# A change to a kernel

A Trainium2 kernel in Tile. Each change is traced through the code before it is run; then its result is given, and at the end why.

## The inputs

From the reference program:

~~~python
D_MODEL = 1024
BATCH = 1
SEQ = 1024
DEPTH = 1
DEC_BATCH = 8
DEC_SEQ = 1
PAST_LEN = 4096
PAGE_SIZE = 128
N_HEADS_A = 8
HEAD_DIM_A = 64
D_ATTN = N_HEADS_A * HEAD_DIM_A
DILATED_PATTERNS = ((128, 1), (512, 4), (2048, 16))
MAX_WINDOW = 2048
NUM_BUCKETS = 32
MAX_DISTANCE = 2048
N_HEADS_B = 16
HEAD_DIM_B = 64
D_INNER = N_HEADS_B * HEAD_DIM_B
N_SSM_GROUPS = 2
HEADS_PER_GROUP = N_HEADS_B // N_SSM_GROUPS
D_STATE = 128
CONV_WIDTH = 4
SSD_CHUNK = 128
D_XBC = D_INNER + 2 * N_SSM_GROUPS * D_STATE
D_MIX = D_ATTN + D_INNER
D_IN_PROJ = 3 * D_ATTN + D_INNER + D_XBC + N_HEADS_B
N_MEM = 256
N_HEADS_X = 4
HEAD_DIM_X = D_MODEL // N_HEADS_X
D_FF = ((8 * D_MODEL // 3 + 127) // 128) * 128
EPS = 1e-6
NEG_INF = -1e30
kernel_name = "hymba_dilated_ssd_macaron_step"
~~~

The reference program's inputs, by name, type and shape:

~~~text
x_prompt: float32 [1, 1024, 1024]
x_sample: float32 [8, 1, 1024]
cache_win_k: float32 [1, 8, 2048, 8, 64]
cache_win_v: float32 [1, 8, 2048, 8, 64]
cache_conv: float32 [1, 8, 3, 1536]
state_ssm: float32 [1, 8, 16, 64, 128]
cache_mem_k: float32 [1, 8, 256, 4, 256]
cache_mem_v: float32 [1, 8, 256, 4, 256]
mem_prompt: float32 [1, 256, 1024]
rel_bias: float32 [32, 8]
g_ffn1: float32 [1, 1024]
w1_gate: float32 [1, 1024, 2816]
w1_up: float32 [1, 1024, 2816]
w1_down: float32 [1, 2816, 1024]
g_mix: float32 [1, 1024]
w_in: float32 [1, 1024, 4112]
conv_w: float32 [1, 4, 1536]
conv_b: float32 [1, 1536]
dt_bias: float32 [1, 16]
a_log: float32 [1, 16]
d_skip: float32 [1, 16]
g_ssm: float32 [1, 1024]
w_out: float32 [1, 1536, 1024]
g_mem: float32 [1, 1024]
w_ck: float32 [1, 1024, 1024]
w_cv: float32 [1, 1024, 1024]
g_cross: float32 [1, 1024]
w_cq: float32 [1, 1024, 1024]
w_co: float32 [1, 1024, 1024]
g_ffn2: float32 [1, 1024]
w2_gate: float32 [1, 1024, 2816]
w2_up: float32 [1, 1024, 2816]
w2_down: float32 [1, 2816, 1024]
g_final: float32 [1024]
~~~

## The kernel

This version passes the check below. Parts that the changes do not touch are left out, as marked.

~~~python
import math
from contextlib import ExitStack, nullcontext
import numpy as np
import concourse.bass as bass
import concourse.tile as tile
from concourse import mybir
from concourse._compat import with_exitstack
F32 = mybir.dt.float32
F32R = mybir.dt.float32r
I32 = mybir.dt.int32
AF = mybir.ActivationFunctionType
OP = mybir.AluOpType
# ... lines 13 to 16 left out
T = SEQ + NDEC
DM = 1024
DFF = 2816
KD = DM // 128
EPS = 1e-6
NEG = -1e30
TGS = ((0, 344), (344, 344), (688, 344))
NTT = SEQ // 128
PA = 388
GR = ((0, PA), (PA, PA), (2 * PA, T - 2 * PA))
# ... lines 27 to 29 left out
FACTOR_ENG = "PPPPDDPPPPPPDP"
# ... lines 31 to 38 left out
def _shape_constants():
# ... lines 40 to 43 left out
    one = (np.arange(32)[:, None] == _bucket(d)[None]) & (c > 0)[None]
# ... lines 45 to 50 left out
    row = np.arange(128)
# ... lines 52 to 58 left out
def tile_step(ctx, tc, a, o):
# ... lines 60 to 67 left out
    st = {}
    def phase(es, side="left", **pools):
        for key, bufs in pools.items():
            st["n"] = st.get("n", 0) + 1
            st[key] = es.enter_context(tc.tile_pool(name=f"{key}{st['n']}", bufs=bufs, side=side, reuse_waits="tile"))
# ... lines 73 to 75 left out
        tag, bufs = (("x1", 4), ("x1", 4), ("x2", 2), ("x3", 2))[k // 2]
# ... lines 77 to 83 left out
    sq_, acc_, g1_, u1_ = ring("tu", 4, PA), ring("ts", 3, PA), ring("tg", 2, PA), ring("tv", 2, 344)
    ip = sq_(128).bitcast(I32)
    nc.gpsimd.iota(ip, pattern=[[1, 128]], base=0, channel_multiplier=-1)
    ident = cp.tile([128, 128], F32, name="ident")
    nc.vector.tensor_scalar(ident, ip, 0.0, None, op0=OP.is_equal)
    triu = cp.tile([128, 128], F32, name="triu")
    nc.vector.tensor_scalar(triu, ip, 0.0, None, op0=OP.is_ge)
    one_d = cp.tile([128, 1], F32, name="one_d")
    nc.vector.memset(one_d, 1.0 / DM)
    one_g = cp.tile([128, 1], F32, name="one_g")
    nc.vector.memset(one_g, 1.0 / 512)
# ... lines 95 to 97 left out
    def PT(name="pt"):
        return pp.tile([128, 4, 128], F32, name=name, tag="t", bufs=2)
    def PO(name="po"):
        return pp.tile([128, 512], F32, name=name, tag="o", bufs=1)
    pair = ExitStack()
    def banks(shape, bufs):
        pair.close()
        st["n"] = st.get("n", 0) + 1
        st["pair"] = pair.enter_context(tc.tile_pool(name=f"pair{st['n']}", bufs=bufs, space=PSUM, reuse_waits="tile"))
        st["shape"], st["bufs"] = shape, bufs
# ... lines 108 to 110 left out
    banks((128, 512), 2)
    flat = lambda p: p.rearrange("p a b -> p (a b)")
    cols = {name: i * 8 for i, name in enumerate(ROWS[:6])}
    cols["g_final"] = 108
    vin = sq_(128)[:116]
    nc.scalar.dma_start(vin, a["rows"])
    gv = cp.tile([128, 116], F32, name="gv")
    pv = PT("pv")
    nc.tensor.transpose(pv[:, 0, :116], vin, ident[:116, :116])
# ... lines 120 to 123 left out
    def rstd(out, ms):
        pn, n = out.shape
        v, y, w = (cp.tile([128, 12], F32, name=nm, tag=nm, bufs=4)[:pn, :n] for nm in ("rs_v", "rs_y", "rs_w"))
        nc.vector.tensor_scalar(v, ms, EPS, None, op0=OP.add)
        nc.vector.tensor_scalar(w.bitcast(I32), v.bitcast(I32), 1, None, op0=OP.logical_shift_right)
        nc.vector.tensor_scalar(y.bitcast(I32), w.bitcast(I32), -1.0, float(0x5f3759df), op0=OP.mult, op1=OP.add)
        for i in range(3):
# ... lines 131 to 137 stand in the diff
        pf = flat(PT("prow"))
        for j in range(parts):
            q = min(j * w, n - w)
# ... lines 141 to 150 stand in the diff
    def norm(g, **kw):
        return {"g": g, "xh": [A(f"xh{k}") for k in range(KD)], "xl": [A(f"xl{k}") for k in range(KD)], **kw}
    def nstat(N, x, k, ti, eng=nc.gpsimd):
        t0, n = N["groups"][ti]
        s = slice(t0, t0 + n)
        acc = N["acc"][ti]
        q = N["sq"](n) if k else acc
        nc.scalar.activation(q, x[k][:, s], AF.Square)
# ... lines 159 to 165 stand in the diff
        nc.vector.scalar_tensor_tensor(l, x[k][:, s], g, h.bitcast(F32), op0=OP.mult, op1=OP.subtract)
    def wt(name, dt):
        return wp.tile([128, 1024], dt, name=name, tag="w", bufs=4)
    def wload(src, dve=0, dst=None):
        raw = wp.tile([128, 1040], F32, name="wr", tag="wr", bufs=2)
# ... lines 171 to 175 left out
        hi, lo = dst or (wt(nm, F32R) for nm in ("wh", "wl"))
        nc.scalar.copy(hi[:, :w], raw[:, :w])
# ... lines 178 to 192 left out
    P0, P1, R = (slice(t0, t0 + n) for t0, n in GR)
    NR = GR[2][1]
    MATS = ("B11", "B21", "B22", "T2", "T3", "T1", "T4")
    def pair_of(q, name, n):
        return tuple(q.tile([128, n], F32R, name=name + i) for i in "hl")
    def put(dst, src, eng):
        nc.scalar.copy(dst[0], src)
        eng.tensor_sub(dst[1], src, dst[0].bitcast(F32))
    def factors(es, side, F, names):
        phase(es, side, fr=1)
        for nm in names:
            n, w = (KD, NR) if nm == "R" else (KD // 2, PA)
            F[nm] = [pair_of(st["fr"], f"{nm}{k}", w) for k in range(n)]
# ... lines 206 to 232 stand in the diff
            normed(b, x, g, r, k, R)
            put(F["R"][k], b, nc.gpsimd if k % 2 else nc.vector)
    SUMS = {"S1": ("A21", "A22", OP.add), "S2": ("S1", "A11", OP.subtract), "S3": ("A11", "A21", OP.subtract),
            "S4": ("A12", "S2", OP.subtract)}
    def two(n):
        t = wt("fw", F32R)
        return t[:, :n], t[:, n:2 * n]
    def split(hl, src, like=lambda t: t, eng=None):
        hi, lo = like(hl[0]), like(hl[1])
        if not eng:
            st["turn"] = not st.get("turn")
            eng = nc.vector if st["turn"] else nc.gpsimd
        nc.scalar.copy(hi, src)
        eng.tensor_sub(lo, src, hi.bitcast(F32))
# ... lines 247 to 249 left out
        st["load"] = nc.sync.dma_start(t if len(src.shape) == 2 else t.rearrange("p (k c) -> p k c", c=src.shape[2]), src).ins
        return t
    def three(ps, w, j, v, start, stop):
        js = slice(j * 128, (j + 1) * 128)
        for i, (l, m) in enumerate(((w[0], v[0]), (w[0], v[1]), (w[1], v[0]))):
# ... lines 255 to 261 stand in the diff
            if not m:
                return wt("fs", F32)
            if not held:
                held.append(rp.tile([128, T], F32, name="fs", tag="r"))
            return held[0]
        sets = [[PD("fb") for _ in range(3)] + [PO("fb")], [flat(PT("fb")) for _ in range(2)] + [PS("fb"), PS("fb")]]
        cut = lambda p: p[:, :2 * NR].rearrange("p (i t) -> p i t", t=NR)
        sets = [([p[:, :PA] for p in q[:3]], cut(q[3])) for q in sets]
        for bk, _ in sets:
            h = F["B11"][0][0]
            nc.tensor.matmul(bk[1], h[:, :128], h, start=True, stop=True, skip_group_check=True)
        def bank_set():
            st["set"] = not st.get("set")
            return sets[st["set"]]
# ... lines 276 to 280 left out
        def gate_up(m):
            q = m % 2
            t, e, out = {}, {}, []
            def mat(name):
                if not t:
                    g_, u_ = raw_(cols_of(wg, m * 128)), raw_(cols_of(wu, m * 128))
                    t.update(A11=g_[:, :512], A12=g_[:, 512:], A21=u_[:, :512], A22=u_[:, 512:], sums=sums_of(m))
                if name in SUMS:
                    sums = t["sums"]
                    for nm in {"S2": ("S1", "S2"), "S1": ()}.get(name, (name,)):
                        add_up(nm, t, sums[:, :512] if nm in ("S1", "S3") else sums[:, 512:1024])
                return split(two(512), t[name])
            def rest(name, w):
                i = name in ("A21", "A22")
                first, last = name in ("A11", "A21"), name in ("A12", "A22")
                for j in range(4):
                    three(e["rb"][:, int(i)], w, j, F["R"][j + (4 if name in ("A12", "A22") else 0)], first and j == 0, last and j == 3)
            def product(name, b, f, first, late):
                def mm(w):
                    if not e:
                        e["bk"], e["rb"] = bank_set()
                    if name in ("A21", "A22") and not late:
                        rest(name, w)
                    if f:
                        for j in range(4):
                            three(e["bk"][b], w, j, F[f][j], first and j == 0, j == 3)
                    if name in ("A11", "A12") and not late:
                        rest(name, w)
# ... lines 309 to 313 left out
            def rest_end2():
                put(Hd["R"][q], e["hr"], nc.vector)
            def seed():
                nc.scalar.copy(e["bk"][1], e["bk"][0])
            def kept(name, b):
                def ev():
                    e[name] = acc_(PA)
                    nc.scalar.copy(e[name], e["bk"][b])
                return ev
            def silu():
                e["g0"] = g1_(PA)
                nc.scalar.activation(e["g0"], e["bk"][0], AF.Silu)
            def up1():
                e["u1"] = sq_(PA)
                nc.vector.tensor_add(e["u1"], e["bk"][1], e["s1"])
            def gate1():
                e["g1"] = g1_(PA)
                nc.vector.tensor_add(e["g1"], e["bk"][2], e["U2"])
                nc.scalar.activation(e["g1"], e["g1"], AF.Silu)
            def hid1():
                u1 = e["u1"]
                nc.vector.scalar_tensor_tensor(u1, u1, 0.5, e["g1"], op0=OP.mult, op1=OP.mult)
                if Hd["plain"]:
                    put(Hd["B22" if q else "B12"], u1, nc.vector)
                elif q:
                    b12, t1 = Hd["b"]
                    nc.vector.tensor_sub(t1, u1, t1)
                    put(Hd["T2"], t1, nc.vector)
            def hid1b():
                if q and not Hd["plain"]:
                    b12, u1 = Hd["b"][0], e["u1"]
                    put(Hd["B22"], u1, nc.gpsimd)
                    nc.vector.tensor_sub(b12, u1, b12)
                    put(Hd["T3"], b12, nc.gpsimd)
            def hid0():
                u0 = e["u0"] = sq_(PA)
                nc.vector.scalar_tensor_tensor(u0, e["bk"][1], 0.5, e["g0"], op0=OP.mult, op1=OP.mult)
                put(Hd["B21" if q else "B11"], u0, nc.vector)
# ... lines 352 to 354 left out
            def hid0b():
                if not late:
# ... lines 357 to 360 left out
                elif q:
                    nc.vector.tensor_sub(u0, u0, Hd["b"][1])
                    put(Hd["T4"], u0, nc.gpsimd)
                else:
                    nc.vector.tensor_sub(u0, u1, u0)
                    put(Hd["T1"], u0, nc.gpsimd)
                    Hd["b"] = (u1, u0)
            late = m == 0
            for name, b, f, first, evs in (
                    ("A11", 0, "B11", True, (seed,)), ("A12", 0, "B21", False, (silu,)), ("S2", 1, "T2", False, (kept("U2", 1),)),
                    ("S1", 2, "T1", True, (kept("s1", 2),)), ("S3", 1, "T3", False, (up1,)), ("S4", 2, "B22", False, (gate1, hid1, hid1b)),
                    ("A21", None, None, False, ()), ("A22", 1, "T4", False, (hid0 if late else ends, hid0b))):
                if late and name == "A21":
                    continue
# ... lines 375 to 381 stand in the diff
            out, raws = [], []
            twice = lambda t: t.rearrange("p (i c) -> p i c", i=2)
            for c in range(2):
                t, U = {}, []
                def mats(names, c=c, t=t):
                    cs = slice(c * 256, (c + 1) * 256)
                    if not raws:
                        raws.extend(raw_(wd[m * 128:(m + 1) * 128]) for m in (m0, m0 + 1))
                    if not t:
                        wa, wb = (twice(r_)[:, :, cs] for r_ in raws)
                        t.update(A11=wa[:, 0], A21=wa[:, 1], A12=wb[:, 0], A22=wb[:, 1], wa=wa, wb=wb, sums=sums_of(1))
                    if names[0] in SUMS:
                        i = 0 if names[0] == "S1" else 2
                        for j, nm in enumerate(() if i else ("S1", "S2", "S3", "S4")):
                            add_up(nm, t, t["sums"][:, j * 256:(j + 1) * 256])
                        hl = split(two(512), t["sums"][:, i * 256:(i + 2) * 256], eng=nc.gpsimd)
                    else:
                        hl = split(two(512), t["wa" if names[0] == "A11" else "wb"], twice, eng=nc.gpsimd)
                    return [tuple(h[:, i * 256:(i + 1) * 256] for h in hl) for i in range(2)]
                def add(x_, b):
                    nc.vector.tensor_add(x_, x_, b)
                def moved(x_, b):
                    t_ = acc_(PA)
                    nc.scalar.copy(t_, b)
                    nc.gpsimd.tensor_add(x_, x_, t_)
                def first(W, c=c, U=U):
                    for u in range(2):
                        bk, r2 = bank_set()
                        U.append({"b": bk, "x": (x[2 * c + u], x[2 * c + u + 4]), "r": r2, "j": u})
                    for e in U:
                        three(e["b"][0], W[0], e["j"], Hd["B11"], True, True)
                        nc.scalar.copy(e["b"][1], e["b"][0])
# ... lines 414 to 416 left out
                def sums12(W, U=U):
                    for i, b, f, r_ in ((0, 2, "T1", 1), (1, 1, "T2", 0)):
                        for e in U:
                            three(e["b"][b], W[i], e["j"], Hd[f], i == 0, True)
                            add(e["x"][r_][:, P1], e["b"][b])
                def sums34(W, U=U):
                    for i, b, f, r_ in ((1, 2, "B22", 0), (0, 1, "T3", 1)):
                        for e in U:
                            three(e["b"][b], W[i], e["j"], Hd[f], False, True)
                            add(e["x"][r_][:, P1], e["b"][b])
                def final(W, U=U):
                    for i, b, f in ((0, 0, "B21"), (1, 1, "T4")):
                        for e in U:
                            three(e["b"][b], W[i], e["j"], Hd[f], False, True)
                            if i:
                                add(e["x"][1][:, P0], e["b"][1])
                            else:
                                moved(e["x"][0][:, P0], e["b"][0])
                        for e in U:
                            three(e["r"][:, i], W[i], e["j"], Hd["R"][1], False, True)
                            add(e["x"][i][:, R], e["r"][:, i])
                for names, mm in ((("A11", "A21"), first), (("S1", "S2"), sums12), (("S3", "S4"), sums34), (("A12", "A22"), final)):
                    out.append((lambda names=names, mats=mats: mats(names), mm, ()))
            return out
        AHEAD = 1
        def run(units):
            slots, W, left = [], {}, []
# ... lines 444 to 447 left out
            for i in range(-AHEAD, len(slots)):
# ... lines 449 to 456 left out
                todo, left = left, []
# ... lines 458 to 463 left out
            while left:
                todo, left = left, []
# ... lines 466 to 469 left out
        def down_last(m0):
            W = {}
# ... lines 472 to 519 left out
    ph, pr_, sv, sx = ExitStack(), ExitStack(), ExitStack(), ExitStack()
    phase(sv, su=1)
    su = st["tp"] = st["su"]
    F = factors(pr_, "right", {}, MATS[:3] + ("R",))
# ... lines 524 to 573 left out
    def mem_k(m):
        W = queue.pop(0)
# ... lines 576 to 587 left out
    def mem_v(i, ps):
        q4, h = i // 2, i % 2
        W = queue.pop(0)
# ... lines 591 to 609 left out
        tiles = [(t, xin[t].shape[0], xin[t]) for t in range(t0, t1)]
# ... lines 611 to 618 left out
    def prep(k):
        ts = [sq_(PA) for _ in range(4)] if k % 2 else [acc_(PA), acc_(PA), acc_(PA), g1_(PA)]
        b11, b12, b21, b22 = ts
        for b, i, s in ((b11, k, P0), (b12, k, P1), (b21, k + 4, P0), (b22, k + 4, P1)):
            normed(b, x, "g_ffn1", r, i, s)
        eng = lambda i: nc.vector if FACTOR_ENG[i + 7 * (k % 2)] == "D" else nc.gpsimd
# ... lines 625 to 646 left out
    def bias_in(i):
# ... lines 648 to 651 left out
        def rest():
            p = flat(PT("prb"))
            nc.tensor.matmul(p[:nr, :n], wm, hot, start=True, stop=True)
            rb = stage()[:nr, :n]
            nc.scalar.copy(rb, p[:nr, :n])
            nc.sync.dma_start(r_scr[:, c:c + n] if c < RP else bd_scr[:, c - RP:c - RP + n], rb)
# ... lines 658 to 660 left out
    for e in START:
# ... lines 662 to 666 left out
        elif e == "l":
# ... lines 668 to 670 left out
        elif e == "w":
            w_next(nw)
            nw += 1
        elif e == "h":
            bs.append(bias_in(nb))
            nb += 1
        elif e == "b":
            bs.pop(0)()
        elif e == "x":
            x_in(*groups.pop(0))
        elif e == "R":
            rows_in()
        elif e == "f":
            sx.close()
            factors(pr_, "right", F, MATS[3:])
        elif e == "k":
            mem_k(nk)
            nk += 1
        elif e == "v":
# ... lines 690 to 693 left out
        elif e in "0123":
            prep(int(e))
        elif e == "r":
            prep_r(F, x, "g_ffn1", r)
    taps_in()
    sv.close()
    phase(ph, fh=1)
    def mid1(m):
        if m == 3:
            with tc.issue_after(st["load"]):
                nc.sync.dma_start(o[10][0, :, 0:2], a["cache_conv"][0, :, 1:3])
        if m >= 4 and m % 2 == 0 and m < 20:
            h = m // 2 - 2
            with tc.issue_after(st["load"]):
                nc.sync.dma_start(u_scr[h], r_scr[h:h + 1].broadcast_to([128, RP]))
    mx0, lx = ExitStack(), ExitStack()
    M = {}
    def turn1():
        pr_.close()
        phase(mx0, "right", ap=1)
        phase(lx, lw=1)
        M.update(norm("g_mix", **stats(GR, sq_, g1_)))
    def fin1(b, ti):
        t0, n = GR[ti]
        nsplit(M, x, b, slice(t0, t0 + n))
        nstat(M, x, b, ti)
        if ti == 2:
            nc.sync.dma_start(x_scr[b * 128:(b + 1) * 128], x[b])
    ffn(x, F, a["w1_gate"][0], a["w1_up"][0], a["w1_down"][0], fin1, turn1, mid1)
    lx.close()
    ph.close()
    w_in = a["w_in"][0]
    mx = ExitStack()
    hx = ExitStack()
    phase(hx, hp=3)
    phase(mx, mp=1)
    mp = st["tp"] = st["mp"]
    pre = ExitStack()
    late = []
    def flush():
        while late:
            late.pop()()
    def proj(N, W, evac, name="pj", banks=None):
        for ti, (t0, n) in enumerate(TGS):
            s = slice(t0, t0 + n)
            p = banks[ti] if banks else PD(name)
            dense(p[:, :n], [(blk(W, k), (N["xh"][k][:, s], N["xl"][k][:, s])) for k in range(KD)])
            evac(p[:, :n], s, n)
            if not ti:
                flush()
    r = M["r"]
    def qkv(hp):
        tag = "hb" if hp % 2 else "ha"
        q32, k32, v32 = (H(tag, nm)[:, :T] for nm in ("q32", "k32", "v32"))
        for i, (dst, sc) in enumerate(((q32, 0.125), (k32, 1.0), (v32, 1.0))):
            W = wload(cols_of(w_in, i * 512 + hp * 128))
# ... lines 750 to 752 left out
        pd8 = PT("pd8")
        for i, v in enumerate((q32, k32, v32)):
            nc.tensor.transpose(pd8[:8, i], v[:, SEQ:T], ident)
        for i, n in ((0, 2), (2, 1)):
            c8 = acc_()[:8, :n * 128]
            nc.vector.tensor_copy(c8, flat(pd8)[:8, i * 128:(i + n) * 128])
# ... lines 759 to 762 left out
    def conv_block(m):
        W = wload(cols_of(w_in, 2560 + m * 128))
# ... lines 765 to 768 left out
        def ev(p, s, n):
# ... lines 770 to 774 left out
            nc.scalar.copy(tail, raw[:, SEQ:SEQ + 11])
            cv = tq.tile([128, SEQ], F32, name="cv", tag="cv", bufs=1)
            nc.scalar.activation(cv, raw[:, 3:3 + SEQ], AF.Identity, scale=hw(3), bias=hv[:, gg, 0, mi:mi + 1])
            for i in range(3):
                nc.vector.scalar_tensor_tensor(cv, raw[:, i:i + SEQ], hw(i), cv, op0=OP.mult, op1=OP.add)
            th = raw[:, 3:3 + SEQ]
            nc.scalar.activation(th, cv, AF.Tanh)
            nc.vector.scalar_tensor_tensor(cv, th, 1.0, cv, op0=OP.add, op1=OP.mult)
            nc.sync.dma_start(xbc_scr[m * 128:(m + 1) * 128], cv)
            def rows():
                q = PD("pcv")
                nc.tensor.transpose(q[:11, :128], tail, ident)
                cvo = tq.tile([16, 128], F32, name="cvo", tag="cvo", bufs=1)[:11]
                nc.scalar.copy(cvo, q[:11, :128])
                nc.sync.dma_start(o[4][0, 0][:, m * 128:(m + 1) * 128], cvo[0:3])
                nc.sync.dma_start(o[10][0, :, 2, m * 128:(m + 1) * 128], cvo[3:11])
            late.append(rows)
        proj(M, W, ev, "pxbc")
    def z_block(m, tag=sq_):
        W = wload(cols_of(w_in, 1536 + m * 128))
        def ev(p, s, n):
# ... lines 796 to 798 left out
            nc.vector.scalar_tensor_tensor(th, th, 1.0, p, op0=OP.add, op1=OP.mult)
# ... lines 800 to 802 left out
    phase(pre, pq=1)
# ... lines 804 to 878 left out
    at = ExitStack()
    phase(at, tq=1)
    tq = st["tq"]
    SL = lambda name, bufs, dt=F32: tq.tile([128, 1024], dt, name=name, tag=name, bufs=bufs)
    def attention(hp, q32, k32, v32):
# ... lines 884 to 899 left out
        for e in range(2):
# ... lines 901 to 914 left out
            for b in range(NTT):
# ... lines 916 to 924 left out
                nm = tmp("nm", shape=(128, 1), bufs=4)
# ... lines 926 to 969 left out
    phase(sp_, sp=1)
# ... lines 971 to 1068 left out
    def ssd(g, c):
# ... lines 1070 to 1087 left out
        p = PT("pcb")
        nc.tensor.matmul(p[:, 0], B[:, ck], C[:, ck], start=True, stop=True)
        nc.tensor.transpose(p[:, 1], B[:, ck], ident)
# ... lines 1091 to 1093 left out
        nc.scalar.copy(btk, p[:, 1])
# ... lines 1095 to 1097 left out
        p = PT("pxt")
        for j in range(4):
            nc.tensor.transpose(p[:, j], xc[4 * g + j][:, ck], ident)
        pst = PS("pst")
        xd = []
        for u in range(2):
            h4 = slice(g * 8 + u * 4, g * 8 + u * 4 + 4)
            xdt = g1_(256)
            nc.vector.tensor_mul(v8(xdt, 64), v8(flat(p)[:, u * 256:(u + 1) * 256], 64), b64(dtk[:, c, h4], 4))
# ... lines 1107 to 1109 left out
            xd.append(xdt)
        py = PO("py")
# ... lines 1112 to 1119 left out
        for j in range(4):
            m = 4 * g + j
            nc.vector.scalar_tensor_tensor(xc[m][:, ck], xc[m][:, ck], dsk[:, m:m + 1], py[:, j * 128:(j + 1) * 128],
                                           op0=OP.mult, op1=OP.add)
# ... lines 1124 to 1127 left out
        else:
            nc.scalar.copy(hn, pst)
        hst[g] = hn
    def state_out(g):
        p = PT("phs")
        for j in range(4):
            nc.tensor.transpose(p[:, j], hst[g][:, j * 128:(j + 1) * 128], ident)
        sg = sp.tile([128, 1024], F32, name="hsg", tag="E", bufs=2)[:, :512].rearrange("p (j n) -> p j n", n=128)
        nc.scalar.copy(sg, p)
        st["late"] = nc.sync.dma_start(o[5][0, 0, g * 8:g * 8 + 8].rearrange("(j e) p n -> (e p) j n", e=2), sg).ins
    def gate(g, ti):
# ... lines 1139 to 1141 left out
        for u in range(2):
            zt = (sp.tile([128, 1024], F32, name="zt", tag="E", bufs=2) if g and ti == 2 else H("ha", "zt"))[:, :2 * n].rearrange("p (j t) -> p j t", t=n)
            m = 4 * g + 2 * u
            nc.sync.dma_start(zt, z_scr[m * 128:(m + 2) * 128, s].rearrange("(j p) t -> p j t", p=128))
            for j in range(2):
                e = nc.vector if g and j else nc.gpsimd
                e.tensor_mul(xc[m + j][:, s], xc[m + j][:, s], zt[:, j])
                nc.scalar.activation(zt[:, j], xc[m + j][:, s], AF.Square)
            zs.append(zt)
        nc.gpsimd.tensor_add(zs[0], zs[0], zs[1])
        acc = zs[0][:, 0]
        nc.gpsimd.tensor_add(acc, acc, zs[0][:, 1])
        late.append(lambda: nc.scalar.copy(rg[g][:, s], rstd_row(acc, one_g)))
    def gate_split(g, ti):
        t0, n = TGS[ti]
        s = slice(t0, t0 + n)
        for m in range(4 * g, 4 * g + 4):
            nc.scalar.activation(yh[m][:, s], xc[m][:, s], AF.Copy, scale=gain("g_ssm", m))
            nc.vector.scalar_tensor_tensor(yl[m][:, s], xc[m][:, s], gain("g_ssm", m), yh[m][:, s].bitcast(F32),
                                           op0=OP.mult, op1=OP.subtract)
    cct = mp.tile([128, 6, NDEC, 3], F32, name="cct")
# ... lines 1163 to 1165 left out
    def dec_conv(g):
# ... lines 1167 to 1170 left out
        pf = flat(PT("pcc"))
        for m in range(6):
            nc.tensor.transpose(pf[:, m * 24:(m + 1) * 24], cc_[:, m * 128:(m + 1) * 128], ident[:24, :24])
        nc.vector.tensor_copy(cct.rearrange("p m b i -> p (m b i)"), pf[:, :144])
        wb = lambda i: hv[:, g, i, :, None].to_broadcast([128, 6, NDEC])
# ... lines 1176 to 1182 left out
        nc.vector.scalar_tensor_tensor(xd, ct, 1.0, xd, op0=OP.add, op1=OP.mult)
        nc.vector.tensor_mul(dtx[g], xd[:, 0:4], ddb[:, 0, g * 4:g * 4 + 4])
        p = PT("pbc")
        for j in range(2):
            nc.tensor.transpose(p[:8, j], xd[:, 4 + j], ident)
        bcT = sq_()[:8, :256]
        nc.vector.tensor_copy(bcT, flat(p)[:8, :256])
        nc.sync.dma_start(bc_scr[g], bcT)
    def dec_ssm(g, b0):
        sv = H("hb", "sv")[:, :1024].rearrange("p (b j n) -> p b j n", b=2, n=128)
        hs = slice(g * 8, g * 8 + 8)
        for u in range(2):
            b = b0 + u
            nc.sync.dma_start(sv[:, u], a["state_ssm"][0, b, hs].rearrange("(j e) p n -> (e p) j n", e=2))
            bb = acc_()[:, :256]
# ... lines 1198 to 1203 left out
            nc.vector.tensor_mul(t1, sv[:, u], bb[:, None, 128:].to_broadcast([128, 4, 128]))
            nc.vector.tensor_reduce(yd[g][:, :, b], t1, mybir.AxisListType.X, OP.add)
            nc.sync.dma_start(o[11][0, b, hs].rearrange("(j e) p n -> (e p) j n", e=2), sv[:, u])
    def dec_out(g):
        nc.vector.tensor_mul(dtx[g], xcd[:, g, 0:4], dsk[:, g * 4:g * 4 + 4, None].to_broadcast([128, 4, NDEC]))
# ... lines 1209 to 1213 left out
    def w_out2(part, mp):
        W = wload(w_out[part * 512:(part + 1) * 512].rearrange("(k p) n -> p k n", p=128)[:, :, mp * 256:(mp + 1) * 256])
        return [[tuple(t[:, k * 256 + i * 128:k * 256 + i * 128 + 128] for t in W) for k in range(4)] for i in range(2)]
    def wout_o(mp):
        for i, W in enumerate(w_out2(0, mp)):
            rows = slice((2 * mp + i) * 128, (2 * mp + i + 1) * 128)
            for t0, n in TGS:
                s = slice(t0, t0 + n)
                t_ = sq_()
# ... lines 1223 to 1227 left out
    def wout_a(mp):
        for i, W in enumerate(w_out2(1, mp)):
# ... lines 1230 to 1232 left out
            for t0, n in TGS:
# ... lines 1234 to 1236 left out
                t_ = sq_()
                nc.vector.tensor_mul(t_, p[:, :n], rg[0][:, s])
                nc.gpsimd.tensor_add(x[m][:, s], x[m][:, s], t_)
    yh, yl, rg = [None] * 8, [None] * 8, [None] * 2
# ... lines 1241 to 1259 left out
    rg[0] = sp.tile([128, T], F32, name="rg0", tag="bc4", bufs=4)
    big = lambda nm: sp.tile([128, T], F32R, name=nm, tag="bc4", bufs=4)
    rg[1] = big("rg1").bitcast(F32)
    gates = {0: (0, 0), 1: (0, 1), 2: (0, 2), 5: (1, 0), 7: (1, 1)}
    for c in range(NTT):
        ssd(1, c)
        flush()
# ... lines 1267 to 1272 left out
        if c == 1:
            oh, ol = [], []
            for k in range(4):
# ... lines 1276 to 1278 left out
                nc.scalar.copy(h_, ot)
                nc.vector.tensor_sub(l_, ot, h_.bitcast(F32))
                oh.append(h_)
                ol.append(l_)
        if c > 1 and c % 2:
            wout_o(c // 2 - 1)
        if c == 3:
            for m in range(4):
                yh[m], yl[m] = A(f"yh{m}"), A(f"yl{m}")
            for ti in range(3):
                gate_split(0, ti)
    flush()
    dec_out(1)
    state_out(1)
    x = [None] * KD
    wout_o(3)
    for mp_ in range(2):
        wout_a(mp_)
    for m in range(4, 8):
        yh[m], yl[m] = (H(tag, nm, F32R)[:, :T] if m < 7 else big(nm) for nm, tag in (("yh", "ha"), ("yl", "hb")))
    for ti in range(3):
        if ti == 2:
            gate(1, ti)
            flush()
        gate_split(1, ti)
    for mp_ in range(2, 4):
        wout_a(mp_)
    N = norm("g_cross", **stats(TGS, acc_, sq_))
    for m in range(KD):
        W = wload(w_out[1024:].rearrange("(k p) n -> p k n", p=128)[:, :, m * 128:(m + 1) * 128])
        for ti, (t0, n) in enumerate(TGS):
# ... lines 1310 to 1312 left out
            t_ = sq_()
            nc.vector.tensor_mul(t_, p[:, :n], rg[1][:, s])
            nc.vector.tensor_add(x[m][:, s], x[m][:, s], t_)
            nstat(N, x, m, ti)
        nc.sync.dma_start(x2_scr[m * 128:(m + 1) * 128], x[m])
    for ti in range(3):
        for m in range(KD):
            nsplit(N, x, m, slice(TGS[ti][0], sum(TGS[ti])))
    sp_.close()
    mx.close()
    w_cq, w_co = a["w_cq"][0], a["w_co"][0]
    r = N["r"]
    cc = ExitStack()
    phase(cc, cq=1)
    cq = st["tp"] = st["cq"]
    banks((128, 512), 1)
    acts = [None] * KD
# ... lines 1330 to 1333 left out
    nc.vector.tensor_reduce(fold, ident.rearrange("p (g j) -> p j g", j=32)[:, :8], mybir.AxisListType.X, OP.add)
    def cross_q(h):
        q32[h] = [H(tag, "q32")[:, :T] for tag in ("ha", "hb")]
        cqd = cq.tile([8, 256], F32, name="cqd", tag="cqd", bufs=2)
        for d in range(2):
            W = wload(cols_of(w_cq, h * 256 + d * 128))
# ... lines 1340 to 1342 left out
            proj(N, W, ev, "pcq", [PS("pcq"), st["pair"].tile([128, 512], F32, name="pcq", tag="q", bufs=1), PO("pcq")] if h + 1 == d else None)
            def rows(d=d, q=q):
                p8 = PD("pq8")
                nc.tensor.transpose(p8[:8, :128], q[:, SEQ:T], ident)
# ... lines 1347 to 1349 left out
            late.append(rows)
        if h == 3:
            flush()
    def cross_dec(h):
# ... lines 1354 to 1358 left out
        for b0 in (0, 4):
            qb = cq.tile([128, 4, 256], F32, name="cqb", tag="cqb", bufs=1)
            nc.sync.dma_start(qb, bass.AP(tensor=cq_scr.tensor, offset=cq_scr[h, b0].offset, ap=[[0, 128], [1, 1024]]))
            for mt in range(2):
                kt = cached(a["cache_mem_k"], b0, mt)
                for b in range(4):
                    nc.vector.tensor_tensor_reduce(kt[:, b], kt[:, b], qb[:, b], 1.0, 0.0, OP.mult, OP.add,
# ... lines 1366 to 1371 left out
        pf = flat(p)[:8, :256]
        nc.vector.tensor_reduce(nm8[:, 0:1], pf, mybir.AxisListType.X, OP.max)
        nc.vector.tensor_scalar(nm8[:, 0:1], nm8[:, 0:1], -1.0, None, op0=OP.mult)
        nc.scalar.activation(S8, pf, AF.Exp, bias=nm8[:, 0:1], accum_out=nm8[:, 1:2])
# ... lines 1376 to 1404 left out
    def cross_att(h):
# ... lines 1406 to 1417 left out
        for hf in range(2):
            qh, ql = (cq.tile([128, 2, 512], F32R, name=nm, tag="qs", bufs=2) for nm in ("qh", "ql"))
            cs = slice(hf * 512, (hf + 1) * 512)
            for d in range(2):
                nc.scalar.copy(qh[:, d], q32[h][d][:, cs])
                nc.vector.tensor_sub(ql[:, d], q32[h][d][:, cs], qh[:, d].bitcast(F32))
            pr = X(4, "cpr")[:, :1024].rearrange("p (j m) -> p j m", m=256)
            for tt in range(2):
# ... lines 1426 to 1433 left out
                nm = tmp("cnm", shape=(128, 2), bufs=4)
                nc.vector.tensor_reduce(nm, ps, mybir.AxisListType.X, OP.max)
                nc.vector.tensor_scalar(nm, nm, -1.0, None, op0=OP.mult)
                sm = tmp("csm", shape=(128, 2), bufs=4)
                for u in range(2):
                    nc.scalar.activation(pr[:, tt * 2 + u], ps[:, u], AF.Exp, bias=nm[:, u:u + 1], accum_out=sm[:, u:u + 1])
# ... lines 1440 to 1444 left out
            for mt in range(2):
                p = PT("pct")
                for j in range(4):
                    nc.tensor.transpose(p[:, j], pr[:, j, mt * 128:(mt + 1) * 128], ident)
                nc.scalar.copy(th[:, mt], flat(p))
                nc.vector.tensor_sub(tl[:, mt], flat(p), th[:, mt].bitcast(F32))
            for d in range(2):
# ... lines 1452 to 1458 left out
                if h < 2:
                    og = cq.tile([128, 512], F32, name="cog", tag="cog", bufs=2)
                    nc.scalar.copy(og, po)
                    row = h * 256 + d * 128
                    nc.sync.dma_start(co_scr[row:row + 128, cs], og)
                else:
                    h_, l_ = (t[:, cs] for t in acts[2 * h + d])
                    nc.scalar.copy(h_, po)
                    nc.vector.tensor_sub(l_, po, h_.bitcast(F32))
    def cross_in(k):
# ... lines 1469 to 1471 left out
        nc.scalar.copy(h_, ot)
# ... lines 1473 to 1480 left out
    cross_q(3)
    for k in range(4):
        cross_in(k)
    acts[4:] = [(A("coh"), A("col")) for _ in range(4)]
    cross_dec(2)
    cross_att(2)
    cross_dec(3)
    cross_att(3)
    banks((128, 512), 2)
    cc.close()
    hx.close()
    ph, pl, pr_ = ExitStack(), ExitStack(), ExitStack()
    phase(ph, fh=1)
    F = factors(pl, "left", {}, MATS[:3])
    x = [None] * KD
    N = stats(GR, acc_, sq_)
    wco = lambda half, m: w_co[half * 512:half * 512 + 512].rearrange("(k p) n -> p k n", p=128)[:, :, m * 128:(m + 1) * 128]
    for m in range(KD):
        x[m] = X(m, f"x{m}")
        nc.sync.dma_start(x[m], x2_scr[m * 128:(m + 1) * 128])
        W = wload(wco(0, m))
        for t0, n in TGS:
            s = slice(t0, t0 + n)
# ... lines 1504 to 1509 stand in the diff
        for m in range(KD):
            if not ti:
                t = A("cw")
                W[m] = wload(wco(1, m), dst=(t[:, :512], t[:, 512:1024]))
# ... lines 1514 to 1527 stand in the diff
        pl.close()
        pr_.close()
        phase(yx, "right", lw=1)
        st["tp"] = st["lw"]
        st["sqs"] = st["lw"].tile([128, T], F32, name="fsq")
    def fin2(b, ti):
        t0, n = GR[ti]
        s = slice(t0, t0 + n)
        acc = st["sqs"][:, s]
        q = st["lw"].tile([128, PA], F32, name="fq", tag="fq", bufs=3)[:, :n] if b else acc
        nc.scalar.activation(q, x[b][:, s], AF.Square)
        if b:
            (nc.vector if ti == 2 else nc.gpsimd).tensor_add(acc, acc, q)
        nc.scalar.activation(x[b][:, s], x[b][:, s], AF.Copy, scale=gain("g_final", b))
        if b == KD - 1:
# ... lines 1543 to 1549 left out
    def final_rstd(ti):
        pf = PO("pfs")
        for j, (t, tk) in enumerate(blocks(ti)):
            nc.tensor.matmul(pf[:tk.stop - tk.start, j:j + 1], st["sqs"][:, tk], one_d, start=True, stop=True)
        f = tmp("fr", shape=(128, 4), bufs=3)
        full = 3 if ti < 2 else 2
        rstd(f[:, :full], pf[:, :full])
        if full < 3:
            rstd(f[:NDEC, 2:3], pf[:NDEC, 2:3])
        return f
    def emit(ti):
        for j, (t, tk) in enumerate(blocks(ti)):
# ... lines 1562 to 1565 left out
            elif j % 2:
                ps = [flat(PT("pfn")) for _ in range(2)]
            else:
                ps = [PS("pf") for _ in range(2)]
            for k in range(KD):
                nc.tensor.transpose(ps[k // 4][:w, k % 4 * 128:k % 4 * 128 + 128], x[k][:, tk], ident)
# ... lines 1572 to 1578 stand in the diff
        'mem_prompt', 'rel_bias', 'g_ffn1', 'w1_gate', 'w1_up', 'w1_down', 'g_mix', 'w_in', 'conv_w', 'conv_b',
        'dt_bias', 'a_log', 'd_skip', 'g_ssm', 'w_out', 'g_mem', 'w_ck', 'w_cv', 'g_cross', 'w_cq', 'w_co', 'g_ffn2',
        'w2_gate', 'w2_up', 'w2_down', 'g_final']
_OUTS = [((1, 1024, 1024), 'float32'), ((8, 1, 1024), 'float32'), ((1, 1, 1024, 8, 64), 'float32'),
         ((1, 1, 1024, 8, 64), 'float32'), ((1, 1, 3, 1536), 'float32'), ((1, 1, 16, 64, 128), 'float32'),
         ((1, 1, 256, 4, 256), 'float32'), ((1, 1, 256, 4, 256), 'float32'), ((1, 8, 1, 8, 64), 'float32'),
         ((1, 8, 1, 8, 64), 'float32'), ((1, 8, 3, 1536), 'float32'), ((1, 8, 16, 64, 128), 'float32')]
def kernel(**inputs):
# ... lines 1587 to 1591 left out
    given["rows"] = np.concatenate([np.asarray(given.pop(name)).reshape(-1, 128) for name in ROWS])
# ... lines 1593 to 1598 left out
    for i, (shape, dtype) in enumerate(_OUTS):
        outs.append(nc.dram_tensor(f"out_{i}_dram", shape, mybir.dt.from_np(np.dtype(dtype)), kind="ExternalOutput").ap())
# ... lines 1601 to 1604 left out
~~~

## The check

Each version is built for the chip and then run in the instruction-level simulator with its race detector on. The run must end, and the outputs must be finite and agree with the reference within bounds. A version can fail by a data race, a semaphore race, a deadlock, NaN or inf, wrong values, a read of memory that it has not written, or a refusal by the build. The simulator fills memory that was never written with NaN and refuses most reads of bytes that still belong to an earlier tile. Tile gives a tile its slot at its first write; tiles of one tag take their slots in the order in which the code first writes them, while other ready work may be reordered; a deadlock over slots is found when the kernel is built.

## Change 1, to the kernel above

~~~diff
--- before.py
+++ after.py
@@ -131,7 +131,7 @@
             nc.vector.scalar_tensor_tensor(w, y, -0.5, y, op0=OP.mult, op1=OP.mult)
             nc.vector.tensor_mul(w, w, v)
             nc.vector.scalar_tensor_tensor(out if i == 2 else y, w, 1.5, y, op0=OP.add, op1=OP.mult)
-    def rstd_row(acc, one):
+    def rstd_start(acc, one):
         n = acc.shape[1]
         parts = -(-n // 128)
         w = -(-n // parts)
@@ -141,10 +141,15 @@
             nc.tensor.matmul(pf[:w, 500 + j:501 + j], acc[:, q:q + w], one, start=True, stop=True)
         c = cp.tile([128, 4], F32, name="rs_c", tag="rs_c", bufs=4)
         rstd(c[:w, :parts], pf[:w, 500:500 + parts])
-        for j in range(parts):
-            q = min(j * w, n - w)
-            nc.tensor.transpose(pf[:, q:q + w], c[:w, j:j + 1].to_broadcast([w, 128]), ident[:w, :w])
-        return pf[:, :n]
+        def finish(pf=None):
+            pf = flat(PT("prow")) if pf is None else pf
+            for j in range(parts):
+                q = min(j * w, n - w)
+                nc.tensor.transpose(pf[:, q:q + w], c[:w, j:j + 1].to_broadcast([w, 128]), ident[:w, :w])
+            return pf[:, :n]
+        return finish
+    def rstd_row(acc, one):
+        return rstd_start(acc, one)()
     def stats(groups, acc, sq):
         return {"groups": groups, "acc": [acc(n) for _, n in groups], "sq": sq,
                 "r": rp.tile([128, T], F32, name="r", tag="r")}
@@ -159,7 +164,10 @@
         if k:
             N["add", ti] = (nc.vector if k == KD - 1 else eng).tensor_add(acc, acc, q).ins
         if k == KD - 1:
-            nc.scalar.copy(N["r"][:, s], rstd_row(acc, one_d))
+            row = rstd_start(acc, one_d)
+            N["row", ti] = lambda *bank: nc.scalar.copy(N["r"][:, s], row(*bank))
+            if not N.get("later"):
+                N["row", ti]()
     def nsplit(N, x, k, s):
         g, h, l = gain(N["g"], k), N["xh"][k][:, s], N["xl"][k][:, s]
         nc.scalar.activation(h, x[k][:, s], AF.Copy, scale=g)
@@ -206,27 +214,6 @@
         return F
     def normed(out, x, g, r, k, s):
         nc.vector.scalar_tensor_tensor(out, x[k][:, s], gain(g, k), r[:, s], op0=OP.mult, op1=OP.mult)
-    def prep_p0(F, x, g, r):
-        F["b"] = []
-        for k in range(KD):
-            b = hid("pb")
-            normed(b, x, g, r, k, P0)
-            put(F["B11" if k < 4 else "B21"][k % 4], b, nc.gpsimd if k % 2 else nc.vector)
-            F["b"].append(b)
-    def prep_p1(F, x, g, r):
-        for k in range(KD // 2):
-            b11, b21, b12, b22 = F["b"][k], F["b"][k + 4], hid("pb"), hid("pb")
-            normed(b12, x, g, r, k, P1)
-            nc.gpsimd.tensor_sub(b11, b12, b11)
-            normed(b22, x, g, r, k + 4, P1)
-            put(F["B22"][k], b22, nc.gpsimd)
-            nc.vector.tensor_sub(b12, b22, b12)
-            nc.vector.tensor_sub(b22, b22, b11)
-            put(F["T1"][k], b11, nc.gpsimd)
-            put(F["T2"][k], b22, nc.vector)
-            nc.vector.tensor_sub(b21, b21, b22)
-            put(F["T3"][k], b12, nc.vector)
-            put(F["T4"][k], b21, nc.gpsimd)
     def prep_r(F, x, g, r):
         for k in range(KD):
             b = u1_(NR)
@@ -255,7 +242,7 @@
             nc.tensor.matmul(ps, l[:, js], m, start=bool(start and not i), stop=bool(stop and i == 2), skip_group_check=True)
     def hid(name, dt=F32):
         return st["fh"].tile([128, PA], dt, name=name, tag="hP", bufs=14)
-    def ffn(x, F, wg, wu, wd, fin, turn, mid=None):
+    def ffn(x, F, wg, wu, wd, fin, turn, mid=None, rest_in=None):
         Hd = {}
         held = []
         def sums_of(m):
@@ -375,7 +362,11 @@
                 out.append((lambda name=name: mat(name), product(name, b, f, first, late), evs))
             if late:
                 for name in ("A11", "A12", "A21", "A22"):
-                    out.append((lambda name=name: mat(name), lambda w, name=name: rest(name, w),
+                    def only(w, name=name):
+                        if name == "A11" and rest_in:
+                            rest_in(sets[not st["set"]][0][2])
+                        rest(name, w)
+                    out.append((lambda name=name: mat(name), only,
                                 (rest_end, rest_end2) if name == "A22" else ()))
             return out
         def down(m0):
@@ -1504,6 +1495,23 @@
             p = PD("pco")
             dense(p[:, :n], [(blk(W, k), (acts[k][0][:, s], acts[k][1][:, s])) for k in range(4)])
             nc.vector.tensor_add(x[m][:, s], x[m][:, s], p[:, :n])
+    N["later"] = True
+    F["v"] = {}
+    def prep_p0(k):
+        b = F["v"]["B21" if k >= 4 else "T1", k % 4] = hid("pb")
+        normed(b, x, "g_ffn2", N["r"], k, P0)
+        put(F["B11" if k < 4 else "B21"][k % 4], b, nc.gpsimd if k % 2 else nc.vector)
+    def prep_p1(k):
+        v = F["v"]
+        b11, b21, b12, b22 = v["T1", k], v["B21", k], *((hid("pb"), hid("pb")) if k < 3 else (g1_(PA), g1_(PA)))
+        normed(b12, x, "g_ffn2", N["r"], k, P1)
+        normed(b22, x, "g_ffn2", N["r"], k + 4, P1)
+        nc.vector.tensor_sub(b11, b12, b11)
+        put(F["B22"][k], b22, nc.gpsimd)
+        nc.vector.tensor_sub(b12, b22, b12)
+        nc.vector.tensor_sub(b22, b22, b11)
+        nc.gpsimd.tensor_sub(b21, b21, b22)
+        v["T2", k], v["T3", k], v["T4", k] = b22, b12, b21
     W = {}
     for ti, (t0, n) in enumerate(GR):
         s = slice(t0, t0 + n)
@@ -1514,14 +1522,26 @@
             p = PD("pco")
             dense(p[:, :n], [(blk(W[m], k), (acts[4 + k][0][:, s], acts[4 + k][1][:, s])) for k in range(4)])
             nc.vector.tensor_add(x[m][:, s], x[m][:, s], p[:, :n])
-            nstat(N, x, m, ti, nc.vector if ti else nc.gpsimd)
+            nstat(N, x, m, ti)
+            if ti and not m:
+                N["row", ti - 1]()
+            if ti == 1 and m:
+                prep_p0(m - 1)
+            if ti == 2 and m:
+                if m == 1:
+                    prep_p0(KD - 1)
+                elif m % 2:
+                    prep_p1(m // 2 - 1)
+    prep_p1(3)
     mx0.close()
     r = N["r"]
     factors(pr_, "right", F, ("R",) + MATS[3:])
-    with tc.issue_after(N["add", 1]):
-        prep_p0(F, x, "g_ffn2", r)
-    prep_p1(F, x, "g_ffn2", r)
-    prep_r(F, x, "g_ffn2", r)
+    for nm, eng in (("T2", nc.vector), ("T1", nc.gpsimd), ("T3", nc.vector), ("T4", nc.gpsimd)):
+        for k in range(KD // 2):
+            put(F[nm][k], F["v"][nm, k], eng)
+    def rest2(bank):
+        N["row", 2](bank)
+        prep_r(F, x, "g_ffn2", r)
     yx = ExitStack()
     fr = {}
     def turn2():
@@ -1572,7 +1592,7 @@
             nc.vector.tensor_scalar(yt[:w, :512], ps[0][:w], fr[ti][:w, j:j + 1], None, op0=OP.mult)
             nc.scalar.activation(yt[:w, 512:], ps[1][:w], AF.Copy, scale=fr[ti][:w, j:j + 1])
             nc.sync.dma_start(o[0][0, tk] if t < NTT else o[1][:, 0], yt[:w])
-    ffn(x, F, a["w2_gate"][0], a["w2_up"][0], a["w2_down"][0], fin2, turn2)
+    ffn(x, F, a["w2_gate"][0], a["w2_up"][0], a["w2_down"][0], fin2, turn2, rest_in=rest2)
     yx.close()
     ph.close()
 _INS = ['x_prompt', 'x_sample', 'cache_win_k', 'cache_win_v', 'cache_conv', 'state_ssm', 'cache_mem_k', 'cache_mem_v',
~~~

### Trace

1. Hunks in order.
 - `rstd_row` splits into `rstd_start` (a PT tile, columns 500 up, then `c`) and `finish` (a second PT tile or a given bank).
 - `nstat` stores `N["row", ti]`, and calls it at once unless `N["later"]` is set.
 - The old `prep_p0` and `prep_p1` go.
 - `ffn` gains `rest_in`; `only` passes it `sets[not st["set"]][0][2]`.
 - New `prep_p0(k)` and `prep_p1(k)` use `hid` (tag hP, 14 slots) and `g1_` (ring tg, 2 slots).
 - The second w_co loop calls the rows and preps; `nstat` drops its engine choice.
 - After it, the T puts run in a loop, `rest2` is defined, and `issue_after(N["add", 1])` goes.
 - The last call passes `rest_in=rest2`.

2. `rstd_start`. For n = 388: parts = 4, w = 97, q = 0, 97, 194, 291. The matmuls write columns 500..503 and `rstd` takes them into `c[:97, :4]`. For n = 256: parts = 2, w = 128. `finish` writes `pf[:, q:q + w]`, so all of `pf[:, :n]` is written before the copy reads it. At j = 3 the end is 388. No unwritten column is returned.

3. Does the second PT tile overfill tag "t" (`bufs=2`)? In ffn1, `sets` holds two PT tiles while `fin1` reaches `nstat`. The older form needed one slot for its "prow". Now the first tile's last reader is `rstd`, and the second tile's first write is a transpose that needs `c`, which `rstd` produces. The first is therefore releasable before the second needs a slot, so one free slot serves both in turn. The body of `down_last` is left out; the printed demand at any moment is still one tile. No cycle appears here.

4. Closures. `row` and `s` are locals of each `nstat` call, so `N["row", 0]` keeps ti = 0's slice. Norms without "later" run `N["row", ti]()` immediately: ffn1's M and the cross norm. `N = stats(GR, acc_, sq_)` precedes `N["later"] = True`, and both precede the `nstat` loop. `c` has tag rs_c with 4 buffers, and at most the rows of three groups hold one each. `c` for ti = 2 lives into the ffn, whose printed code calls no `rstd_start` before `rest2`.

5. The loop by hand.
 - ti = 0: at m = 7 row 0 is stored.
 - ti = 1, m = 0: `N["row", 0]()` writes `r[:, P0]`. m = 1 gives `prep_p0(0)`, m = 4 gives `prep_p0(3)`, m = 7 gives `prep_p0(6)`; row 1 is stored in m = 7's `nstat`.
 - ti = 2, m = 0: row 1 writes `r[:, P1]`. m = 1: `prep_p0(7)`. m = 3, 5, 7: `prep_p1(0)`, `(1)`, `(2)`; after the loop `prep_p1(3)`.

 `prep_p1(0)` needs `v["T1", 0]` from `prep_p0(0)` and `v["B21", 0]` from `prep_p0(4)`; `prep_p1(3)` needs `prep_p0(7)`. All come earlier. `x[k][:, P0]` is final after ti = 0 and `x[k][:, P1]` after ti = 1, while ti = 2 adds only to columns 776..1031. No stale x or r is read.

6. Slots of hP. The T puts now wait for `factors(pr_, "right", ...)`, after `mx0.close()`, so no pb tile frees early. Count: 8 from `prep_p0`, 2 each from `prep_p1(0..2)`: 8 + 6 = 14, equal to `bufs=14`. `prep_p1(3)` takes two from `g1_`, whose ring has 2. Would a fifteenth request arise before the puts? No printed `hid` or `g1_` call lies between. Other hP users, if the `Hd` pairs are among them (their allocation is left out), are written in the ffn, after the puts in code order. Tight, but it closes.

7. Values. Code order in `prep_p1`: b11 = B12 − B11, put of B22, b12 = B22 − B12, b22 = B22 − b11, b21 = B21 − b22. The removed code formed the same four differences. `put(F["B22"][k], b22, nc.gpsimd)` reads b22 before it is overwritten, and Tile orders that write-after-read. The same holds for B11 and B21, put by `prep_p0` before b11 and b21 change in place. Names: T2 = b22, T3 = b12, T4 = b21, and T1 stays b11 under key ("T1", k). The loop looks up `F["v"][nm, k]` for exactly these. B11, B21, B22 come from `factors(pl, "left", {}, MATS[:3])`, made before the loop. The GpSimd operands are all SBUF; the Trainium skill's ban on GpSimd touching PSUM is respected.

8. The bank in `only`. `rest2` runs at the late "A11" unit of m = 0, after `product` has called `bank_set`, so `st["set"]` is a bool and names m = 0's set. `not st["set"]` picks the other, not yet given to m = 1 since m = 1's products follow in `out` order; the body of `run` is partly left out, but its AHEAD = 1 concerns operand preparation. Element `[0][2]` is a `[:, :PA]` view of that set's third tile, 388 columns against 256 needed.

9. Do the transposes spoil accumulation there? The Trainium skill's PSUM page says a `first_mm` write clears the bits of its whole bank in the quadrants written. The seeded bits that matter are in `bk[1]`, a different tile and bank. The next product into index 2 is "S1" with `first` True, so `start` is set at j = 0 and i = 0 and the old data are overwritten. ACT's copy out of the bank stands between; the tile's dependencies order it with both PE accesses.

10. Is R ready before its reader? `only` calls `rest_in` before `rest(name, w)`, and only the four late `rest` units of m = 0 read `F["R"]` before m = 1, since `late` suppresses it inside `mm`. `F["R"]` is allocated in the `factors` call. `prep_r` reads `r[:, R]`, written by `N["row", 2](bank)` one line earlier. The x residuals are changed only by the down stage later.

11. Tag "r" again: `held` takes `rp.tile(..., tag="r")` for m ≥ 1, while `N["r"]` is now read until `prep_r`. With one slot, would the held tile deadlock? m = 0 takes `wt("fs", F32)` instead. The held tile's first write is at m = 1's "S2" unit; `prep_r` is issued at late "A11", with three more rest units after it. Its reads depend on nothing of m = 1, so the slot frees first.

12. Removed `issue_after` was an ordering edge; data dependencies remain tracked. `N["add", ti]` is still assigned, though unused here.

13. Weighing. No fault was followed to a failure. The riskiest new access is the transpose into the other set's third bank, closed by `sets[not st["set"]][0][2]` plus the `first` True of "S1". The exact 14-slot fit comes next, closed by `if k < 3 else (g1_(PA), g1_(PA))`. The remaining doubt lies in omitted lines of `run` and `down_last`. The forecast is a pass.

Verdict before the run: it passes the check (chance of passing: 86 in 100).

### Result

The version passed the check.

## Why change 1 passed

A near version deadlocked:

~~~text
DeadlockException: Deadlock detected!
Tile prow_20209 (needed by I-20210, InstMatmult from kernel.py::148) is waiting for a slot of tag 't' of pool 'psum' (bufs=2); all of that tag's slots are held by fb_20048, fb_20049.
Tile fw_20295 (needed by I-20296, InstTensorCopy from kernel.py::232) is waiting for a slot of tag 'w' of pool 'weights' (bufs=4); all of that tag's slots are held by fw_20186, fw_20206, fw_20260, fw_20275.
Tile fraw_20465 (needed by I-20466, InstDMACopy from kernel.py::237) is waiting for a slot of tag 'wr' of pool 'weights' (bufs=2); all of that tag's slots are held by fraw_20290, fraw_20292.
[cut]
~~~

From that version to this one (the hunks that bear on the fault; 6 others are left out):

~~~diff
--- before.py
+++ after.py
@@ -142,6 +142,6 @@
         c = cp.tile([128, 4], F32, name="rs_c", tag="rs_c", bufs=4)
         rstd(c[:w, :parts], pf[:w, 500:500 + parts])
-        def finish():
-            pf = flat(PT("prow"))
+        def finish(pf=None):
+            pf = flat(PT("prow")) if pf is None else pf
             for j in range(parts):
                 q = min(j * w, n - w)
@@ -166,5 +166,5 @@
         if k == KD - 1:
             row = rstd_start(acc, one_d)
-            N["row", ti] = lambda: nc.scalar.copy(N["r"][:, s], row())
+            N["row", ti] = lambda *bank: nc.scalar.copy(N["r"][:, s], row(*bank))
             if not N.get("later"):
                 N["row", ti]()
@@ -365,5 +365,5 @@
                     def only(w, name=name):
                         if name == "A11" and rest_in:
-                            rest_in()
+                            rest_in(sets[not st["set"]][0][2])
                         rest(name, w)
                     out.append((lambda name=name: mat(name), only,
@@ -1550,6 +1540,6 @@
         for k in range(KD // 2):
             put(F[nm][k], F["v"][nm, k], eng)
-    def rest2():
-        N["row", 2]()
+    def rest2(bank):
+        N["row", 2](bank)
         prep_r(F, x, "g_ffn2", r)
     yx = ExitStack()
~~~

The riskiest point is `rest2`, which runs inside the second `ffn`. There `sets` has taken both slots of tag "t" through `[flat(PT("fb")) for _ in range(2)]`, and `PT` has `bufs=2`.

The near version called `rest_in()` and then `row()` without a bank, so `finish` asked for a third tile with `flat(PT("prow"))`. The message shows `prow_20209` waiting on tag 't' held by `fb_20048` and `fb_20049`. Line 148 counts from the shown hunk to the transpose in `finish`; that the call is row 2 is likely.

The cycle is likely this: the late rest units need `F["R"]`, `prep_r` needs `r[:, R]`, and that needs the prow tile. The fb tiles stay needed by later products, which lie behind those rest units. The four `fw` tiles are operands of those rest units, and the two `fraw` tiles are operands queued behind them.

Here `rest_in(sets[not st["set"]][0][2])` lends a tile of the other set, and `pf = flat(PT("prow")) if pf is None else pf` then requests no third slot of tag "t". The loan is sound because the next product into index 2, "S1", has `first` True and overwrites, and Tile orders the copy out before it. The deciding rule, that a tile waits for a free slot of its tag, comes from the code's `bufs` and the message.

On a chip. No chip run of this version is shown, and a pass in the simulator leaves that open.

The trace in hindsight. Steps 8 and 9 decide it: they show the lent bank is large enough, idle and overwritten afterwards. They do not name the deadlock it avoids.

Step 3 is false or at least inconsistent: "`sets` holds two PT tiles while `fin1` reaches `nstat`", yet "one free slot serves both". Two held of `bufs=2` leave zero free. `fin1`'s request can be met only after an fb tile is released; the pass shows that one was in time, but `down_last` is left out.

Step 8's order of units rested partly on left-out lines of `run`, and step 11's slot count for tag "r" on an unprinted `bufs`. The pass settles these, and the 14-slot fit of 8 + 6 in step 6, for the build and simulator.

To carry over. When a change moves work that needs a PSUM tile into a stage whose long-lived tiles already fill that tag, count the tag's slots and check whether the holders' later uses depend on the moved work; what is left in a lent bank must also not be added to, as here, where its next product overwrites it.
